# A change to a kernel

A Trainium2 kernel in Tile. Each change is traced through the code before it is run; then its result is given, and at the end why.

## The inputs

From the reference program:

~~~python
D_MODEL = 1024
BATCH = 1
SEQ = 512
DEPTH = 2
N_MEM = 256
RMS_EPS = 1e-6
N_SUBNORMS = 6
ML_HEADS = 4
ML_QK_DIM = D_MODEL // 2 // ML_HEADS
ML_V_DIM = D_MODEL // ML_HEADS
ML_CHUNK = 64
ML_GATE_CAP = 15.0
ML_IN_WIDTH = 2 * ML_HEADS * ML_QK_DIM + 2 * D_MODEL + 2 * ML_HEADS
SB_HEADS = 16
SB_HEAD_DIM = D_MODEL // SB_HEADS
SB_BLOCK = 128
XA_HEADS = 4
XA_HEAD_DIM = D_MODEL // XA_HEADS
D_FF = -(-8 * D_MODEL // (3 * 256)) * 256
N_ML_LAYERS = (DEPTH + 1) // 2
N_SB_LAYERS = DEPTH // 2
DEPTH_2 = 1
N_META = 16
HGRN_HEAD_V = 128
HGRN_WIDTH = D_MODEL // 2
HGRN_HEADS = HGRN_WIDTH // HGRN_HEAD_V
HGRN_EXPAND = 128
HGRN_KDIM = HGRN_HEADS * HGRN_EXPAND
CHUNK = 64
POOL_WINDOWS = (2, 4, 8, 16)
POOL_GROUPS = len(POOL_WINDOWS)
POOL_WIDTH = D_MODEL // 2
POOL_GROUP_DIM = POOL_WIDTH // POOL_GROUPS
D_FF_2 = 2816
CONV_WIDTH = 3
EPS = 1e-6
LOG_FLOOR = 1e-30
SPLITS = (HGRN_KDIM, HGRN_KDIM, HGRN_WIDTH, HGRN_WIDTH, POOL_WIDTH, D_MODEL, D_MODEL)
def setup_inputs(seed=0):
    out = dict(first_inputs(seed))
    for name, value in second_inputs(seed + 1).items():
        if name != "x":
            out[name + "_2"] = value
    return out
def setup_inputs(seed=0):
    import zlib
    import numpy as np
    out = dict(_drawn_inputs(seed))
    spreads = {}
    factors = {'ml_head_gain': 2.762,
     'meta_tokens_2': 2.862,
     'mix_norm_post_2': 3.044,
     'hgrn_out_norm_2': 5.481,
     'pool_scale_2': 4.024,
     'ffn_norm_post_2': 3.34,
     'ffn_conv_b_2': 8.0}
    for name, (base, spread) in spreads.items():
        noise = np.random.default_rng([zlib.crc32(name.encode()), seed]).standard_normal(out[name].shape)
        drawn = base * np.exp(spread * noise) if base else spread * noise
        out[name] = __import__('jax').numpy.asarray(drawn.astype(out[name].dtype))
    for name, factor in factors.items():
        out[name] = (out[name] * factor).astype(out[name].dtype)
    return out
~~~

## The kernel

This version passes the check below. Parts that the changes do not touch are left out, as marked.

~~~python
from collections import deque
from contextlib import ExitStack
import concourse.bass as bass
import concourse.tile as tile
from concourse import mybir
from concourse.masks import make_identity
from concourse._compat import with_exitstack
dt = mybir.dt
F32 = dt.float32
F32R = dt.float32r
BF16 = dt.bfloat16
U32 = dt.uint32
# ... lines 13 to 16 left out
P = 128
D = 1024
KC = D // P
S = 512
NM = 16
T = NM + S
EPS = 1e-6
FF = 2816
FC = FF // P
PH = ((0, 2), (2, 4), (4, 6), (6, 8), (8, 11))
HA = (16, 272)
HB = (272, 528)
SLOT = 1056
TABLES = {
# ... lines 31 to 40 left out
    def free(self):
        self.k.free_slots[self.cls].append(self.i)
class K:
    def __init__(self, ctx, tc, I, out, dbg=None):
        self.tc, self.nc, self.I, self.out = tc, tc.nc, I, out
        self.dbg_out = dbg or {}
        nc = self.nc
        self.V, self.A, self.G, self.E = nc.vector, nc.scalar, nc.gpsimd, nc.tensor
        self.cp = ctx.enter_context(tc.tile_pool(name="cp", bufs=1))
# ... lines 50 to 55 left out
        self.banks = {}
        self.xT = self.cp.tile([P, KC, T], F32, tag="xT", name="xT")
        self.HN = self.cp.tile([P, KC, 2, T], F32R, tag="HN", name="HN")
# ... lines 59 to 72 left out
    def S(self, dtype=F32, cls="A", name="s"):
        s = Slot(self, cls)
        s.i = self.free_slots[cls].popleft()
        s.t = self.sp.tile([P, SLOT], dtype, tag=s.i, name=self.nm(name))
        return s
    def set_banks(self, mm, at, o=0):
# ... lines 79 to 84 stand in the diff
        return self.pp.tile([P, 512], F32, tag=f"b{i}", name=self.nm("ps"))
    def tmp(self, tag, shape, dtype=F32, bufs=2):
        return self.np_.tile([P] + list(shape), dtype, tag=tag, name=self.nm(tag), bufs=bufs)
# ... lines 88 to 90 left out
    def act(self, out, in_, func, **kw):
        st = TABLES.get(func)
        if st is not None and st != self.table:
            p = self.A.preload_act_table_set(st).ins
            for i in self.table_users:
                self.after(p, i)
            self.table, self.table_load, self.table_users = st, p, []
        r = self.A.activation(out, in_, func, **kw)
        if st is not None:
            self.after(r.ins, self.table_load)
            self.table_users.append(r.ins)
        return r
    def after(self, ins, prev):
        self.tc.add_manual_dep(
            ins,
            prev.name,
            mybir.DependencyInfo(mybir.DependencyClass.NoSync, mybir.DependencyReason.DATA),
            reason="table order",
        )
    def mm3(self, ps, l, r, start, stop):
        (lh, ll), (rh, rl) = l, r
        mm = self.E.matmul
        mm(ps, lh, rh, start=start, stop=False)
        mm(ps, lh, rl, start=False, stop=False)
        mm(ps, ll, rh, start=False, stop=stop)
    def loadw(self, src, k0, nk, c0, ncol):
        raw = self.S(F32, "W", "wr")
        hi = self.S(F32R, "W", "wh")
# ... lines 119 to 126 left out
    def wpair(self, src, c0, ncol=256, kr=(0, KC), base=0):
        per = max(1, 1024 // ncol)
        nk = kr[1] - kr[0]
        parts = -(-nk // per)
        step = -(-nk // parts)
        ks, slots = [], []
        for k0 in range(kr[0], kr[1], step):
            a, b = self.loadw(src, k0, min(step, kr[1] - k0), c0, ncol)
            ks += a
            slots += b
        return [(h, l) for _, h, l in ks], slots
    def lin(self, w, j, act, rng, evac, ncol=P):
        ps = self.B()[:, : rng[1] - rng[0]]
        n = len(w)
        for k in range(n):
            h, l = w[k]
            c = slice(j * P, j * P + P)
            a = act(k)
            self.mm3(ps, (h[:, c], l[:, c]), (a[0][:, rng[0] : rng[1]], a[1][:, rng[0] : rng[1]]), k == 0, k == n - 1)
        evac(ps)
    def linN(self, w, act, t0, tn, evac):
        ncol = w[0][0].shape[-1]
        ps = self.B()[:tn, :ncol]
        n = len(w)
        for k in range(n):
            a = act(k)
            self.mm3(ps, (a[0][:, t0 : t0 + tn], a[1][:, t0 : t0 + tn]), w[k], k == 0, k == n - 1)
        evac(ps)
# ... lines 155 to 230 stand in the diff
        full = [(rngs[0][0], rngs[1][1])] if rngs[1][1] - rngs[0][0] <= 512 else rngs
        for p in range(nf):
            w, sl = ws(p * 256)
# ... lines 234 to 238 left out
        rest = [ws(p * 256) for p in range(nf, 4)]
        nxt = None
        for hi_, rng in enumerate(rngs):
            for p in range(nf, 4):
                w, sl = rest[p - nf]
                for j in range(2):
                    self.lin(w, j, act, rng, evac(2 * p + j, rng))
                if hi_ == 1:
                    for s in sl:
# ... lines 248 to 255 stand in the diff
    def consts(self):
        V, A, G, nc = self.V, self.A, self.G, self.nc
        c = lambda name, shape, d=F32: self.cp.tile(shape, d, tag=name, name=name)
        self.ident = c("ident", [P, P])
# ... lines 260 to 262 left out
        self.eps = c("eps", [P, 1])
        V.memset(self.eps, EPS)
        gn = c("gn", [P, 256])
        I = self.I
# ... lines 267 to 270 left out
        rows2 = [
            I[n].rearrange("l (c p) -> (l c) p", p=P)
            for n in ("ffn_norm_pre_2", "ffn_norm_post_2", "pool_scale_2", "hgrn_out_norm_2", "hgrn_lower_bounds_2")
        ]
# ... lines 275 to 281 stand in the diff
            for a in rr:
                nc.scalar.dma_start(st[r0 : r0 + a.shape[0]], a)
# ... lines 284 to 289 left out
        self.g_norm = lambda l, i: g((l * 6 + i) * 8)
        self.g_mem, self.g_head, self.g_mixpre, self.g_mixpost = g(96), g(104), g(112), g(120)
        self.g_fpre, self.g_fpost, self.g_pool, self.g_onorm, self.g_lb = g(128), g(136), g(144), g(148), g(152)
        self.g_cw = lambda w: g(156 + w * FC)
        self.g_cb = g(156 + 3 * FC)
    def load_x(self):
        I, nc = self.I, self.nc
        sl = []
        for ti in range(4):
# ... lines 299 to 312 stand in the diff
        raw = []
        for m in range(2):
# ... lines 315 to 317 left out
            ss = self.tmp("st1", [8], bufs=4)
# ... lines 319 to 329 left out
        for c in range(0, KC, 2):
            o = self.S(F32R, "A", "memT")
            ps = self.B("mm")
            for i in range(2):
                for m in range(2):
# ... lines 335 to 341 stand in the diff
        for s in raw:
            s.free()
        return out
    def kv_begin(self, layer):
        return self.memn(), self.wpair(self.I["xa_w_kv"][layer], 0)
    def kv(self, layer, begun=None):
        mt, w0 = begun or self.kv_begin(layer)
        W = self.I["xa_w_kv"][layer]
# ... lines 350 to 368 left out
    def xattn(self, layer, first):
        nc, V, A, E = self.nc, self.V, self.A, self.E
        kT, v = self.kvt
        W = self.I["xa_w_q"][layer]
        qs = {}
# ... lines 374 to 380 stand in the diff
            for h in range(nfst):
# ... lines 382 to 388 left out
        def att(h):
            qv = qs[h].t[:, :1024].rearrange("p (c t) -> p c t", c=2)
            pT = [self.B("at") for _ in range(2)]
            for tp in range(2):
# ... lines 393 to 403 left out
                        )
# ... lines 405 to 411 stand in the diff
                for i in range(2):
                    ti = tp * 2 + i
                    V.tensor_scalar_mul(e[:, i], e[:, i], st[:, 6 + i : 7 + i])
# ... lines 415 to 437 left out
                att(h - 1)
# ... lines 439 to 450 stand in the diff
                    actf(w, n, j, rng, *hid(n))
# ... lines 452 to 454 left out
        ys = [self.S(F32, "A", "y") for _ in range(4)]
        def down(ph):
            k0, k1 = 2 * PH[ph][0], 2 * PH[ph][1]
# ... lines 458 to 464 stand in the diff
                    for rng in one(down_rngs):
                        d = ys[p].t.rearrange("p (c t) -> p c t", c=2)[:, j, rng[0] : rng[1]]
                        if ph == 0:
                            self.lin(w, j, act, rng, lambda ps: self.A.copy(d, ps))
                        else:
# ... lines 470 to 484 stand in the diff
            if p == PH[done][1]:
                down(done)
                done += 1
# ... lines 488 to 499 stand in the diff
        self.lin(w[1][0], j, self.hn, rng, up)
    def mlstm(self):
        nc, V, A, E = self.nc, self.V, self.A, self.E
        I = self.I
        W = I["ml_w_in"][0]
# ... lines 505 to 508 left out
        wg = self.S(F32, "A", "wg")
# ... lines 510 to 513 left out
        bg = self.tmp("st1", [8], bufs=4)
# ... lines 515 to 521 left out
        ps = self.B("at")
        for rng in (HA, HB):
            o = ps[:64, rng[0] - NM : rng[1] - NM]
            for k in range(KC):
                a = self.hn(k)
                self.mm3(o, (wgsv[:, 0, k], wgsv[:, 1, k]), (a[0][:, rng[0] : rng[1]], a[1][:, rng[0] : rng[1]]), k == 0, k == KC - 1)
        wg.free()
        wgs.free()
# ... lines 530 to 536 stand in the diff
            rngs = ((NM, T),)
            wq, s1 = self.wpair(W, h * P, ncol=P)
            wk, s2 = self.wpair(W, 512 + h * P, ncol=P)
# ... lines 540 to 549 stand in the diff
        def att(h, qk, v, og):
            q, k = qk.t[:, :512], qk.t[:, 512:1024]
            sel = self.ident[0:4, h : h + 1].to_broadcast([4, P])
# ... lines 553 to 556 left out
            for si in range(4):
                n0 = si * P
# ... lines 559 to 565 stand in the diff
                    self.act(dd[:, P:w], Mb[:, n0 + P :], AF.Exp, scale=-1.0, bias=acol[:, si, h : h + 1])
                V.tensor_mul(Ps[si], dd[:, :w], sps[:, :w])
            den = self.B("at")
            for si in range(4):
                E.matmul(den[:, si * P :], self.ones, Ps[si], start=si == 0, stop=si == 3)
            eb = self.B("at")
            E.matmul(eb, sel, em, start=True, stop=True)
            num = [self.B("at") for _ in range(2)]
# ... lines 574 to 580 stand in the diff
            hv = qk.t[:, :1024].rearrange("p (c t) -> p c t", c=2)
            for c in range(2):
                V.tensor_mul(hv[:, c], da, num[c])
            sq = pt[0].t[:, :1024].rearrange("p (c t) -> p c t", c=2)
            self.act(sq, hv, AF.Square)
            for hf in range(2):
                ts_ = slice(hf * 256, hf * 256 + 256)
# ... lines 588 to 594 stand in the diff
                    V.scalar_tensor_tensor(hv[:, c, ts_], hv[:, c, ts_], self.g_head(n), r, op0=ALU.mult, op1=ALU.mult)
            ogv = og.t[:, :1024].rearrange("p (c t) -> p c t", c=2)
# ... lines 597 to 601 left out
        for h in range(4):
            og = self.S(F32, "A", "og")
# ... lines 604 to 610 stand in the diff
        self.act(tmp[32:36], th[32:36], AF.Abs)
        self.act(tmp[32:36], tmp[32:36], AF.Exp, scale=-15.0)
# ... lines 613 to 620 left out
        gsc = self.S(F32, "A", "gsc")
# ... lines 622 to 628 stand in the diff
        V.tensor_tensor_scan(M, lf, z[0:4], 0.0, op0=ALU.max, op1=ALU.max)
        V.tensor_add(em, M, Bc)
        self.act(em, em, AF.Exp, scale=-1.0)
        acol = c("acol", [P, 4, 4])
        ps = self.B("at")
        for ti in range(4):
# ... lines 635 to 637 left out
        g2.free()
# ... lines 639 to 644 stand in the diff
            if prev:
# ... lines 646 to 649 left out
    def sb(self, first):
# ... lines 651 to 657 stand in the diff
        A.copy(mk_b, mk)
# ... lines 659 to 663 left out
        qk = {}
        def proj_v(g, w, rng):
            if g not in vp:
                vp[g] = [self.S(F32, "A", "v") for _ in range(2)]
                for s in vp[g]:
# ... lines 669 to 684 stand in the diff
            o = self.B("o")
            E.matmul(o.rearrange("p (a t) -> p a t", a=4), zb, id_b.rearrange("p (a t) -> p a t", a=1).to_broadcast([P, 4, P]), start=True, stop=False)
            for ti in range(4):
                for od in range(2):
# ... lines 689 to 694 left out
                    u = self.S(F32, "A", "u")
# ... lines 696 to 702 stand in the diff
                    at = self.B("at")[:, :n]
# ... lines 704 to 721 stand in the diff
            s.free()
        for g in range(4):
# ... lines 724 to 730 stand in the diff
            if g < 3:
                w, sl = self.wpair(W, 2 * D + (g + 1) * 256)
# ... lines 733 to 738 left out
    def mix(self, first):
        nc, V, A, E, G = self.nc, self.V, self.A, self.E, self.G
        I = self.I
        W = I["w_in_2"][0]
# ... lines 743 to 753 left out
        V.tensor_scalar(lb[:, 4:8], lb[:, 0:4], -1.0, 1.0, op0=ALU.mult, op1=ALU.add)
        mk8 = self.cp.tile([P, 7, P], dt.uint8, tag="mk8", name="mk8")
# ... lines 756 to 762 stand in the diff
# ... lines 763 to 767 left out
        def load_qf(hd):
            return [self.wpair(W, c + hd * P, ncol=P) for c in (0, 512)]
        def proj_qf(hd, w, rng):
            t0, t1 = rng
            if hd not in qks:
                qks[hd] = self.S(F32, "A", "qk")
# ... lines 774 to 783 stand in the diff
            for rng in (FA, FB):
                proj_qf(hd, w, rng)
# ... lines 786 to 797 stand in the diff
        def proj_i(pr):
# ... lines 799 to 807 stand in the diff
        qks, fsl = {}, {}
        def att(h_, og, iv, im):
# ... lines 810 to 813 left out
            V.tensor_scalar(f, f, L1, L0, op0=ALU.mult, op1=ALU.add)
            V.tensor_scalar_max(f, f, 1e-30)
# ... lines 816 to 822 stand in the diff
            self.act(tmp, tmp, AF.Ln)
# ... lines 824 to 826 left out
            acc = self.S(F32, "A", "acc")
# ... lines 828 to 903 left out
            sq = sfs.t[:, T:]
            self.act(sq, ob, AF.Square)
            for t0, t1 in (MA, FB):
# ... lines 907 to 913 stand in the diff
                V.tensor_mul(oc, oc, og.t[:, j * T + t0 : j * T + t1])
                self.split(oc, self.OT[:, h_, 0, t0:t1], self.OT[:, h_, 1, t0:t1])
# ... lines 916 to 925 left out
        def pool(pr):
            w, sl = self.wpair(W, 2048 + pr * 256)
            for j in range(2):
                g = 2 * pr + j
                wd = 2 << g
# ... lines 931 to 937 stand in the diff
                    V.tensor_add(dst[:, d:], src[:, d:], src[:, : T - d])
                    src, dst, oth, d = dst, oth, dst, 2 * d
# ... lines 940 to 943 left out
                nc.sync.dma_start(pj, I["pool_proj_2"][0, g])
                for rng in (MA, FB):
# ... lines 946 to 961 stand in the diff
# ... lines 962 to 965 left out
        for pr in range(2):
            iv, im = proj_i(pr)
# ... lines 968 to 976 left out
        for p in range(4):
            g = {}
            for gi in range(2):
                w, sl = self.wpair(W, 2560 + gi * D + p * 256)
# ... lines 981 to 987 stand in the diff
            wb, s2 = self.wpair(I["w_branch_pool_2"][0], p * 256, kr=(0, 4))
# ... lines 989 to 1004 left out
    def convglu(self, w, n, j, rng, hi, lo):
        V, A = self.V, self.A
# ... lines 1007 to 1009 left out
# ... lines 1010 to 1017 stand in the diff
            return f
        for t0, t1 in (HA, HB):
            if rng[0] <= t0 and t1 <= rng[1]:
# ... lines 1021 to 1027 stand in the diff
        self.lin(w[1][0], j, self.hn, rng, up)
        if t1 == T:
            s.free()
    def store(self, rng):
        for ti in range((rng[0] - NM) // P, (rng[1] - NM) // P):
# ... lines 1033 to 1043 left out
        ps = self.B("at")
# ... lines 1045 to 1049 left out
def model_kernel(ctx, tc, I, out, dbg=None, stop=None):
# ... lines 1051 to 1130 stand in the diff
    "mix_norm_post_2", "w_in_2", "hgrn_lower_bounds_2", "hgrn_out_norm_2", "w_branch_hgrn_2", "pool_proj_2",
    "pool_scale_2", "w_branch_pool_2", "w_out_2", "ffn_norm_pre_2", "ffn_norm_post_2", "ffn_w_gate_2",
# ... lines 1133 to 1141 left out
    arrays, I = {}, {}
# ... lines 1143 to 1145 left out
        I[name] = nc.dram_tensor(f"in_{name}_dram", a.shape, _mybir.dt.from_np(a.dtype), kind="ExternalInput").ap()
# ... lines 1147 to 1151 left out
~~~

## The check

Each version is built for the chip and then run in the instruction-level simulator with its race detector on. The run must end, and the outputs must be finite and agree with the reference within bounds. A version can fail by a data race, a semaphore race, a deadlock, NaN or inf, wrong values, a read of memory that it has not written, or a refusal by the build. The simulator fills memory that was never written with NaN and refuses most reads of bytes that still belong to an earlier tile. Tile gives a tile its slot at its first write; tiles of one tag take their slots in the order in which the code first writes them, while other ready work may be reordered; a deadlock over slots is found when the kernel is built.

## Change 1, to the kernel above

~~~diff
--- before.py
+++ after.py
@@ -79,6 +79,8 @@
         self.banks["mm"] = deque(range(mm))
         self.banks["at"] = deque(range(mm, mm + at))
         self.banks["o"] = deque(range(mm + at, mm + at + o))
+        self.banks["st"] = deque([7])
+        assert mm + at + o <= 7
     def B(self, cls="mm"):
         i = self.banks[cls].popleft()
         self.banks[cls].append(i)
@@ -155,76 +157,108 @@
     def split(self, src, hi, lo, gain=None):
         self.A.copy(hi, src)
         self.V.tensor_sub(lo, src, hi.bitcast(F32))
-    def rstd(self, ss, n, dim, out):
-        l = self.tmp("n1", [272], bufs=4)[:, :n]
-        v = self.tmp("n1", [272], bufs=4)[:, :n]
-        self.act(l, ss, AF.Ln, scale=1.0 / dim, bias=self.eps[:, 0:1])
-        self.V.tensor_scalar(v, ss, 1.0 / dim, EPS, op0=ALU.mult, op1=ALU.add)
+    def rstd(self, ss, n, dim, out, r2=None):
+        n1 = lambda: self.tmp("n1", [272], bufs=5)[:, :n]
+        V = self.V
+        l, v = n1(), n1()
+        if r2 is None:
+            self.act(l, ss, AF.Ln, scale=1.0 / dim, bias=self.eps[:, 0:1])
+            V.tensor_scalar(v, ss, 1.0 / dim, EPS, op0=ALU.mult, op1=ALU.add)
+        else:
+            V.scalar_tensor_tensor(v, ss, 1.0 / dim, r2, op0=ALU.mult, op1=ALU.mult)
+            self.act(l, v, AF.Ln, bias=self.eps[:, 0:1])
+            V.tensor_scalar_add(v, v, EPS)
         self.act(out, l, AF.Exp, scale=-0.5)
-        t = self.tmp("n1", [272], bufs=4)[:, :n]
-        self.V.tensor_mul(t, out, out)
-        self.V.scalar_tensor_tensor(t, t, -0.5, v, op0=ALU.mult, op1=ALU.mult)
-        self.V.scalar_tensor_tensor(out, t, 1.5, out, op0=ALU.add, op1=ALU.mult)
-    def prenorm(self, rng, g):
+        t = n1()
+        V.tensor_mul(t, out, out)
+        V.scalar_tensor_tensor(t, t, -0.5, v, op0=ALU.mult, op1=ALU.mult)
+        V.scalar_tensor_tensor(out, t, 1.5, out, op0=ALU.add, op1=ALU.mult)
+    def new_rb(self):
+        self.RB = self.tmp("rb", [T], bufs=2)
+    def gsplit(self, c, rng, g):
+        t0, t1 = rng
+        x = self.xT[:, c, t0:t1]
+        hi = self.HN[:, c, 0, t0:t1]
+        self.A.mul(hi, x, g(c))
+        self.V.scalar_tensor_tensor(self.HN[:, c, 1, t0:t1], x, g(c), hi.bitcast(F32), op0=ALU.mult, op1=ALU.subtract)
+    def xstat(self, rng):
         t0, t1 = rng
         n = t1 - t0
-        acc = self.tmp("n2", [2, 272], bufs=4)[:, :, :n]
+        acc = self.tmp("n2", [2, 272], bufs=3)[:, :, :n]
         for c in range(0, KC, 2):
             x = self.xT[:, c : c + 2, t0:t1]
             if c == 0:
                 self.act(acc, x, AF.Square)
             else:
-                sq = self.tmp("n2", [2, 272], bufs=4)[:, :, :n]
+                sq = self.tmp("n2", [2, 272], bufs=3)[:, :, :n]
                 self.act(sq, x, AF.Square)
                 self.V.tensor_add(acc, acc, sq)
-        ps = self.B("mm")[:, :n]
+        ps = self.B("st")[:, :n]
         for i in range(2):
             self.E.matmul(ps, self.ones, acc[:, i], start=i == 0, stop=i == 1)
-        r = self.tmp("n1", [272], bufs=4)[:, :n]
-        self.rstd(ps, n, D, r)
-        for c in range(0, KC, 2):
-            h = self.tmp("n2", [2, 272], bufs=4)[:, :, :n]
-            for i in range(2):
-                self.V.scalar_tensor_tensor(h[:, i], self.xT[:, c + i, t0:t1], g(c + i), r, op0=ALU.mult, op1=ALU.mult)
-            self.split(h, self.HN[:, c : c + 2, 0, t0:t1], self.HN[:, c : c + 2, 1, t0:t1])
-    def postnorm(self, rng, y, yacc, g):
+        self.rstd(ps, n, D, self.RB[:, t0:t1])
+    def rcols(self, t0s):
+        rc = self.tmp("rc", [8], bufs=2)
+        for i, (t0, tn) in enumerate(t0s):
+            ps = self.B("st")
+            self.E.transpose(ps[:tn, :P], self.RB[:, t0 : t0 + tn], self.ident)
+            self.V.tensor_copy(rc[:tn, i : i + 1], ps[:tn, 0:1])
+        return rc
+    def postnorm(self, rng, y, yacc, g, rpre, after):
         t0, t1 = rng
         n = t1 - t0
-        ps = self.B("mm")[:, :n]
+        V = self.V
+        n1 = lambda: self.tmp("n1", [272], bufs=5)[:, :n]
+        ps = self.B("st")[:, :n]
         self.E.matmul(ps, self.ones, yacc[:, t0:t1], start=True, stop=True)
-        r = self.tmp("n1", [272], bufs=4)[:, :n]
-        self.rstd(ps, n, D, r)
+        r = self.tmp("n1", [272], bufs=5)[:, :n]
+        if rpre is None:
+            self.rstd(ps, n, D, r)
+        else:
+            r2 = n1()
+            V.tensor_mul(r2, rpre[:, t0:t1], rpre[:, t0:t1])
+            self.rstd(ps, n, D, r, r2)
+            V.tensor_mul(r, r, rpre[:, t0:t1])
+        rb = r.rearrange("p (o t) -> p o t", o=1).to_broadcast([P, 2, n])
         for c in range(0, KC, 2):
             yc = y(c)[:, :, t0:t1]
-            for i in range(2):
-                self.V.scalar_tensor_tensor(yc[:, i], yc[:, i], g(c + i), r, op0=ALU.mult, op1=ALU.mult)
+            if rpre is None:
+                V.tensor_mul(yc, yc, rb)
+            else:
+                for i in range(2):
+                    V.scalar_tensor_tensor(yc[:, i], yc[:, i], g(c + i), r, op0=ALU.mult, op1=ALU.mult)
             x = self.xT[:, c : c + 2, t0:t1]
-            self.V.tensor_add(x, x, yc)
+            V.tensor_add(x, x, yc)
+            if after is not None:
+                for i in range(2):
+                    self.gsplit(c + i, rng, after)
     def hn(self, k):
         return self.HN[:, k, 0], self.HN[:, k, 1]
     def ot(self, k):
         return self.OT[:, k, 0], self.OT[:, k, 1]
-    def outproj(self, ws, act, gpost, after, rngs, nf=1, pre=None, yprev=None):
+    def outproj(self, ws, act, gpost, after, rngs, nf=1, pre=None, yprev=None, ext=None):
+        rpre = self.RB if yprev is not None else None
         if yprev is None:
             ys = [self.S(F32, "A", "y") for _ in range(4)]
         else:
             ys = yprev
         y = lambda c: ys[c // 2].t.rearrange("p (c t) -> p c t", c=2)
         yacc = self.tmp("yacc", [T], bufs=1)
+        last = after == self.store
         def evac(n, rng):
             def f(ps):
                 t0, t1 = rng
                 d = y(n)[:, n % 2, t0:t1]
                 src = ps
                 if yprev is None:
-                    self.A.copy(d, ps)
+                    self.A.mul(d, ps, gpost(n))
                 else:
                     self.V.tensor_add(d, d, ps)
                     src = d
                 if n == 0:
                     self.act(yacc[:, t0:t1], src, AF.Square)
                 else:
-                    sq = self.tmp("t", [528], bufs=5)[:, : t1 - t0]
+                    sq = self.tmp("t", [528], bufs=4)[:, : t1 - t0]
                     self.act(sq, src, AF.Square)
                     self.V.tensor_add(yacc[:, t0:t1], yacc[:, t0:t1], sq)
             return f
@@ -248,8 +282,19 @@
                         s.free()
             if hi_ == 0 and pre is not None:
                 nxt = pre()
-            self.postnorm(rng, y, yacc, gpost)
-            after(rng)
+            if hi_ == 0 and not last:
+                self.new_rb()
+            if last:
+                self.postnorm(rng, y, yacc, gpost, rpre, None)
+                after(rng)
+                continue
+            self.postnorm(rng, y, yacc, gpost, rpre, after)
+            if hi_ == 0 and ext is not None:
+                for c in range(KC):
+                    self.gsplit(c, (ext, rng[0]), after)
+                self.xstat((ext, rng[1]))
+            else:
+                self.xstat(rng)
         for s in ys:
             s.free()
         return nxt
@@ -275,7 +320,7 @@
         rows2.append(I["ffn_conv_w_2"].rearrange("l w (c p) -> (l w c) p", p=P))
         rows2.append(I["ffn_conv_b_2"].rearrange("l (c p) -> (l c) p", p=P))
         for i, rr in enumerate((rows, rows2)):
-            st = self.tmp("n2", [2, 272], bufs=4).rearrange("p a b -> p (a b)")[:, :P]
+            st = self.tmp("n2", [2, 272], bufs=3).rearrange("p a b -> p (a b)")[:, :P]
             if i:
                 V.memset(st[96:], 0.0)
             r0 = 0
@@ -299,14 +344,17 @@
             s = self.S(F32, "A", "xl")
             nc.sync.dma_start(s.t[:, :D], I["x"][0, ti * P : ti * P + P, :])
             sl.append(s)
+        self.new_rb()
+        g = self.g_norm(0, 0)
         for hf in range(2):
+            t0 = NM + hf * 256
             for c in range(KC):
                 ps = self.B("mm" if c % 2 else "at")
                 for i in range(2):
                     self.E.transpose(ps[:, i * P : i * P + P], sl[hf * 2 + i].t[:, c * P : c * P + P], self.ident)
-                d = self.xT[:, c, NM + hf * 256 : NM + hf * 256 + 256]
-                (self.A.copy if c % 2 else self.V.tensor_copy)(d, ps[:, :256])
-            self.prenorm((HA, HB)[hf], self.g_norm(0, 0))
+                self.V.tensor_copy(self.xT[:, c, t0 : t0 + 256], ps[:, :256])
+                self.gsplit(c, (t0, t0 + 256), g)
+            self.xstat((HA, HB)[hf])
         for s in sl:
             s.free()
     def memn(self):
@@ -335,7 +383,7 @@
                     self.E.transpose(ps[:, i * 256 + m * P : i * 256 + m * P + P], raw[m].t[:, (c + i) * P : (c + i + 1) * P], self.ident)
             ov = o.t[:, :1024].rearrange("p (c h t) -> p c h t", c=2, h=2)
             for i in range(2):
-                f = self.tmp("n2", [2, 272], bufs=4)[:, 0, :256]
+                f = self.tmp("n2", [2, 272], bufs=3)[:, 0, :256]
                 self.V.tensor_scalar_mul(f, ps[:, i * 256 : i * 256 + 256], self.g_mem(c + i))
                 self.split(f, ov[:, i, 0], ov[:, i, 1])
             out.append(o)
@@ -374,7 +422,7 @@
         def q_evac(h, j, rng):
             def f(ps):
                 qv = qs[h].t[:, :1024].rearrange("p (c t) -> p c t", c=2)
-                A.copy(qv[:, j, rng[0] - NM : rng[1] - NM], ps)
+                V.tensor_mul(qv[:, j, rng[0] - NM : rng[1] - NM], ps, self.RB[:, rng[0] : rng[1]])
             return f
         nfst = len(first)
         for rng in (HA, HB):
@@ -405,7 +453,7 @@
                 st = self.tmp("st1", [8], bufs=4)
                 V.tensor_reduce(st[:, 0:2], ps.rearrange("p (i m) -> p i m", i=2), axis=AX.X, op=ALU.max)
                 V.tensor_scalar_mul(st[:, 2:4], st[:, 0:2], -1.0 / 16)
-                e = self.tmp("t", [528], bufs=5)[:, :512].rearrange("p (i m) -> p i m", i=2)
+                e = self.tmp("t", [528], bufs=4)[:, :512].rearrange("p (i m) -> p i m", i=2)
                 for i in range(2):
                     self.act(e[:, i], ps[:, i * 256 : i * 256 + 256], AF.Exp, scale=1.0 / 16, bias=st[:, 2 + i : 3 + i], accum_out=st[:, 4 + i : 5 + i])
                 V.reciprocal(st[:, 6:8], st[:, 4:6])
@@ -439,12 +487,12 @@
         att(3)
         for s in kT + v:
             s.free()
-    def ffn(self, gu, Wd, first, actf, gpost, after, rngs, down_rngs=None, pre=None, nf=1):
+    def ffn(self, gu, Wd, first, actf, gpost, after, rngs, down_rngs=None, pre=None, nf=1, nlead=2, ext=None):
         down_rngs = down_rngs or rngs
         hid = lambda k: self.ot(k % 8)
         one = lambda r: [(r[0][0], r[1][1])] if r[1][1] - r[0][0] <= 512 else r
         def gu_pair(p):
-            w = gu(p)
+            w = gu(p, 256)
             for rng in one(rngs):
                 for j in range(2):
                     n = 2 * p + j
@@ -458,7 +506,7 @@
             ws = lambda c0: self.wpair(Wd, c0, kr=(k0, k1))
             act = lambda k: hid(k0 + k)
             if ph == len(PH) - 1:
-                return self.outproj(ws, act, gpost, after, down_rngs, nf=nf, pre=pre, yprev=ys)
+                return self.outproj(ws, act, gpost, after, down_rngs, nf=nf, pre=pre, yprev=ys, ext=ext)
             for p in range(4):
                 w, sl = ws(p * 256)
                 for j in range(2):
@@ -470,15 +518,15 @@
                             self.lin(w, j, act, rng, lambda ps: self.V.tensor_add(d, d, ps))
                 for s in sl:
                     s.free()
-        nfst = len(first)
+        first = first + [gu(n, P) for n in range(len(first), nlead)]
         for rng in rngs:
-            for p in range(nfst):
-                for j in range(2):
-                    actf(first[p], 2 * p + j, j, rng, *hid(2 * p + j))
+            for n in range(nlead):
+                actf(first[n], n, 0, rng, *hid(n))
         for w in first:
             for x in w:
                 for s in x[1]:
                     s.free()
+        nfst = nlead // 2
         done = 0
         for p in range(nfst, FC // 2):
             gu_pair(p)
@@ -488,12 +536,15 @@
         return down(len(PH) - 1)
     def swiglu_gu(self, layer):
         W = self.I["ffn_w_gate_up"][layer]
-        return lambda p: [self.wpair(W, p * 256), self.wpair(W, FF + p * 256)]
+        return lambda p, nc_: [self.wpair(W, p * nc_, nc_), self.wpair(W, FF + p * nc_, nc_)]
     def swiglu(self, w, n, j, rng, hi, lo):
         t0, t1 = rng
-        sg = self.tmp("t", [528], bufs=5)[:, : t1 - t0]
-        h = self.tmp("t", [528], bufs=5)[:, : t1 - t0]
-        self.lin(w[0][0], j, self.hn, rng, lambda ps: self.act(sg, ps, AF.Silu))
+        sg = self.tmp("t", [528], bufs=4)[:, : t1 - t0]
+        h = self.tmp("t", [528], bufs=4)[:, : t1 - t0]
+        def gate(ps):
+            self.V.tensor_mul(sg, ps, self.RB[:, t0:t1])
+            self.act(sg, sg, AF.Silu)
+        self.lin(w[0][0], j, self.hn, rng, gate)
         def up(ps):
             self.V.tensor_mul(h, sg, ps)
             self.split(h, hi[:, t0:t1], lo[:, t0:t1])
@@ -530,7 +581,8 @@
         gs = self.S(F32, "A", "gs")
         g2 = self.S(F32, "A", "g2")
         th, tmp = gs.t[:64, :512], gs.t[:64, 512:1024]
-        self.act(th, ps[:64], AF.Tanh, scale=1.0 / 15, bias=bg[:64, 1:2])
+        V.tensor_mul(th, ps[:64], self.RB[:64, NM:T])
+        self.act(th, th, AF.Tanh, scale=1.0 / 15, bias=bg[:64, 1:2])
         def proj(h):
             qk = self.S(F32, "A", "qk")
             v = self.S(F32, "A", "v")
@@ -540,10 +592,11 @@
             wv, s3 = self.wpair(W, 1024 + h * 256)
             for ri, rng in enumerate(rngs):
                 d = slice(rng[0] - NM, rng[1] - NM)
-                self.lin(wq, 0, self.hn, rng, lambda ps: A.copy(qk.t[:, d], ps))
-                self.lin(wk, 0, self.hn, rng, lambda ps: A.mul(qk.t[:, 512 + rng[0] - NM : 512 + rng[1] - NM], ps, float(P) ** -0.5))
+                self.lin(wq, 0, self.hn, rng, lambda ps: V.tensor_mul(qk.t[:, d], ps, self.RB[:, rng[0] : rng[1]]))
+                self.lin(wk, 0, self.hn, rng, lambda ps: V.scalar_tensor_tensor(
+                    qk.t[:, 512 + rng[0] - NM : 512 + rng[1] - NM], ps, float(P) ** -0.5, self.RB[:, rng[0] : rng[1]], op0=ALU.mult, op1=ALU.mult))
                 for ti in range((rng[0] - NM) // P, (rng[1] - NM) // P):
-                    self.linN(wv, self.hn, NM + ti * P, P, lambda ps: A.copy(v.t[:, ti * 256 : ti * 256 + 256], ps))
+                    self.linN(wv, self.hn, NM + ti * P, P, lambda ps: A.mul(v.t[:, ti * 256 : ti * 256 + 256], ps, rc[:, ti : ti + 1]))
             for s in s1 + s2 + s3:
                 s.free()
             return qk, v
@@ -559,7 +612,7 @@
                 w = 512 - n0
                 sps = self.B("at")
                 E.matmul(sps[:, :w], k[:, n0 : n0 + P], q[:, n0:], start=True, stop=True)
-                dd = self.tmp("t", [528], bufs=5)
+                dd = self.tmp("t", [528], bufs=4)
                 V.scalar_tensor_tensor(dd[:, :P], Mb[:, n0 : n0 + P], acol[:, si, h : h + 1], mask, op0=ALU.subtract, op1=ALU.max)
                 self.act(dd[:, :P], dd[:, :P], AF.Exp, scale=-1.0)
                 if w > P:
@@ -574,7 +627,7 @@
             for c in range(2):
                 for si in range(4):
                     E.matmul(num[c][:, si * P :], v.t[:, si * 256 + c * P : si * 256 + c * P + P], Ps[si], start=si == 0, stop=si == 3)
-            da = self.tmp("t", [528], bufs=5)[:, :512]
+            da = self.tmp("t", [528], bufs=4)[:, :512]
             self.act(da, den, AF.Abs)
             V.tensor_max(da, da, eb)
             V.reciprocal(da, da)
@@ -588,7 +641,7 @@
                 ss = self.B("at")[:, :256]
                 for c in range(2):
                     E.matmul(ss, self.ones, sq[:, c, ts_], start=c == 0, stop=c == 1)
-                r = self.tmp("n1", [272], bufs=4)[:, :256]
+                r = self.tmp("n1", [272], bufs=5)[:, :256]
                 self.rstd(ss, 256, 256, r)
                 for c in range(2):
                     n = 2 * h + c
@@ -604,7 +657,11 @@
             wo, s4 = self.wpair(W, 2048 + h * 256)
             for rng in (HA, HB) if h == 0 else ((NM, T),):
                 for j in range(2):
-                    self.lin(wo, j, self.hn, rng, lambda ps: self.act(og.t[:, j * 512 + rng[0] - NM : j * 512 + rng[1] - NM], ps, AF.Sigmoid))
+                    d = og.t[:, j * 512 + rng[0] - NM : j * 512 + rng[1] - NM]
+                    def oe(ps):
+                        V.tensor_mul(d, ps, self.RB[:, rng[0] : rng[1]])
+                        self.act(d, d, AF.Sigmoid)
+                    self.lin(wo, j, self.hn, rng, oe)
             for s in s4:
                 s.free()
             ogs.append(og)
@@ -622,7 +679,7 @@
         lf, Bc = gsb.t[0:4, :512], gsb.t[0:4, 512:1024]
         M, em = gsc.t[0:4, :512], gsc.t[0:4, 512:1024]
         A.copy(lf, l[32:36])
-        z = self.tmp("t", [528], bufs=5)[:, :512]
+        z = self.tmp("t", [528], bufs=4)[:, :512]
         V.memset(z[0:4], 0.0)
         V.tensor_tensor_scan(Bc, lf, z[0:4], 0.0, op0=ALU.add, op1=ALU.add)
         V.scalar_tensor_tensor(lf, th[0:4], 15.0, Bc, op0=ALU.mult, op1=ALU.subtract)
@@ -639,6 +696,7 @@
         gsb.free()
         self.dbg("a", lf)
         self.dbg("M", M)
+        rc = self.rcols([(NM + i * P, P) for i in range(4)])
         prev = None
         for h in range(4):
             cur = (*proj(h), ogs[h])
@@ -651,7 +709,7 @@
         nc, V, A, E, G = self.nc, self.V, self.A, self.E, self.G
         W = self.I["sb_w_qkv"][0]
         c_ = lambda name, shape, d=F32: self.cp.tile(shape, d, tag=name, name=name)
-        mk = self.tmp("t", [528], bufs=5)[:, :P]
+        mk = self.tmp("t", [528], bufs=4)[:, :P]
         V.memset(mk, 0.0)
         G.affine_select(out=mk, in_=mk, pattern=[[-1, P]], compare_op=ALU.is_ge, fill=-30000.0, base=-1, channel_multiplier=1)
         mk_b = c_("mk_b", [P, P], BF16)
@@ -669,16 +727,15 @@
                     G.memset(s.t[:, :768].rearrange("p (a x) -> p a x", x=192)[:, :, 64:128], 0.0)
             for ti in range((rng[0] - NM) // P, (rng[1] - NM) // P):
                 dst = vp[g][ti // 2].t[:, (ti % 2) * 384 : (ti % 2) * 384 + 384].rearrange("p (a x y) -> p a x y", a=2, y=64)[:, :, 0::2, :]
-                self.linN(w, self.hn, NM + ti * P, P, lambda ps: A.copy(dst, ps.rearrange("p (a x y) -> p a x y", a=2, y=64)))
-        def proj_qk(g, wq, wk, rng):
-            for j in range(2):
-                p = 2 * g + j
-                if p not in qk:
-                    qk[p] = self.S(F32, "A", "qk")
-                s = qk[p].t
-                d = slice(rng[0] - NM, rng[1] - NM)
-                self.lin(wq, j, self.hn, rng, lambda ps: A.mul(s[:, d], ps, 0.125))
-                self.lin(wk, j, self.hn, rng, lambda ps: A.copy(s[:, 512 + rng[0] - NM : 512 + rng[1] - NM], ps))
+                self.linN(w, self.hn, NM + ti * P, P, lambda ps: A.mul(dst, ps.rearrange("p (a x y) -> p a x y", a=2, y=64), rc[:, ti : ti + 1]))
+        def proj_qk(p, wq, wk, j, rng):
+            if p not in qk:
+                qk[p] = self.S(F32, "A", "qk")
+            s = qk[p].t
+            d = slice(rng[0] - NM, rng[1] - NM)
+            r = self.RB[:, rng[0] : rng[1]]
+            self.lin(wq, j, self.hn, rng, lambda ps: V.scalar_tensor_tensor(s[:, d], ps, 0.125, r, op0=ALU.mult, op1=ALU.mult))
+            self.lin(wk, j, self.hn, rng, lambda ps: V.tensor_mul(s[:, 512 + rng[0] - NM : 512 + rng[1] - NM], ps, r))
         def att(g, j):
             p = 2 * g + j
             q, k = qk[p].t[:, :512], qk[p].t[:, 512:1024]
@@ -696,7 +753,7 @@
                     b, nb = u.t[:, :n], u.t[:, 512 : 512 + n]
                     self.act(b, z, AF.Sigmoid)
                     self.act(nb, z, AF.Sigmoid, scale=-1.0)
-                    rest = self.tmp("t", [528], bufs=5)
+                    rest = self.tmp("t", [528], bufs=4)
                     V.memset(rest[:, n : n + 1], 1.0)
                     V.tensor_tensor_scan(rest[:, :n][:, ::-1], nb[:, ::-1], nb[:, ::-1], 1.0, op0=ALU.mult, op1=ALU.min)
                     V.tensor_mul(b, b, rest[:, 1 : n + 1])
@@ -704,18 +761,22 @@
                     for si in range(ti + 1):
                         E.transpose(at[:, si * P : si * P + P], b[:, si * P : si * P + P], self.ident)
                     u.free()
-                    ab = self.tmp("t", [528], bufs=5)[:, :n]
+                    ab = self.tmp("t", [528], bufs=4)[:, :n]
                     A.copy(ab, at)
                     for si in range(ti + 1):
                         vt = vp[g][si // 2].t[:, (si % 2) * 384 + j * 192 + 64 * od :][:, :P]
                         E.matmul(o[:, tt], vt, ab[:, si * P : si * P + P], start=False, stop=ti == 3 and od == 1 and si == ti)
             self.split(o, self.OT[:, p, 0, NM:T], self.OT[:, p, 1, NM:T])
             qk[p].free()
+        first = first + [[self.wpair(W, c + P, P) for c in (0, D)]]
         for rng in (HA, HB):
-            proj_qk(0, first[0][0], first[1][0], rng)
+            for p in range(2):
+                proj_qk(p, first[p][0][0], first[p][1][0], 0, rng)
         for x in first:
-            for s in x[1]:
-                s.free()
+            for y in x:
+                for s in y[1]:
+                    s.free()
+        rc = self.rcols([(NM + i * P, P) for i in range(4)])
         w, sl = self.wpair(W, 2 * D)
         proj_v(0, w, (NM, T))
         for s in sl:
@@ -724,7 +785,8 @@
             if g < 3:
                 wq, s1 = self.wpair(W, (g + 1) * 256)
                 wk, s2 = self.wpair(W, D + (g + 1) * 256)
-                proj_qk(g + 1, wq, wk, (NM, T))
+                for j in range(2):
+                    proj_qk(2 * g + 2 + j, wq, wk, j, (NM, T))
                 for s in s1 + s2:
                     s.free()
             att(g, 0)
@@ -756,7 +818,7 @@
         mk = []
         for li in range(7):
             h = 1 << li
-            m = self.tmp("t", [528], bufs=5)[:, :P]
+            m = self.tmp("t", [528], bufs=4)[:, :P]
             G.memset(m, 0.0)
             r = m.rearrange("p (b a h) -> p b a h", a=2, h=h)[:, :, 1, :]
             nb = P // (2 * h)
@@ -774,10 +836,12 @@
                 if hd % 2 == 0:
                     fsl[hd // 2] = self.S(F32, "A", "fs")
             q, f = qks[hd].t, fsl[hd // 2].t[:, (hd % 2) * T : (hd % 2) * T + T]
-            self.lin(w[0][0], 0, self.hn, rng, lambda ps: A.copy(q[:, t0:t1], ps))
+            r = self.RB[:, t0:t1]
+            self.lin(w[0][0], 0, self.hn, rng, lambda ps: V.tensor_mul(q[:, t0:t1], ps, r))
             def fe(ps):
-                self.act(f[:, t0:t1], ps, AF.Sigmoid)
-                self.act(q[:, T + t0 : T + t1], ps, AF.Sigmoid, scale=-1.0)
+                V.tensor_mul(f[:, t0:t1], ps, r)
+                self.act(q[:, T + t0 : T + t1], f[:, t0:t1], AF.Sigmoid, scale=-1.0)
+                self.act(f[:, t0:t1], f[:, t0:t1], AF.Sigmoid)
             self.lin(w[1][0], 0, self.hn, rng, fe)
         def full_qf(hd):
             w = load_qf(hd)
@@ -786,12 +850,17 @@
             for x in w:
                 for s in x[1]:
                     s.free()
+        def sig(d, rng):
+            def f(ps):
+                V.tensor_mul(d, ps, self.RB[:, rng[0] : rng[1]])
+                self.act(d, d, AF.Sigmoid)
+            return f
         def proj_og(pr):
             og = self.S(F32, "A", "og")
             w, sl = self.wpair(W, 1536 + pr * 256)
             for j in range(2):
                 for rng in (MA, FB):
-                    self.lin(w, j, self.hn, rng, lambda ps: self.act(og.t[:, j * T + rng[0] : j * T + rng[1]], ps, AF.Sigmoid))
+                    self.lin(w, j, self.hn, rng, sig(og.t[:, j * T + rng[0] : j * T + rng[1]], rng))
             for s in sl:
                 s.free()
             return og
@@ -799,9 +868,9 @@
             iv = self.S(F32, "A", "iv")
             im = self.tmp("im", [256], bufs=2)
             w, sl = self.wpair(W, 1024 + pr * 256)
-            self.linN(w, self.hn, 0, NM, lambda ps: A.copy(im[:NM], ps))
+            self.linN(w, self.hn, 0, NM, lambda ps: A.mul(im[:NM], ps, rc[:NM, 4:5]))
             for ti in range(4):
-                self.linN(w, self.hn, NM + ti * P, P, lambda ps: A.copy(iv.t[:, ti * 256 : ti * 256 + 256], ps))
+                self.linN(w, self.hn, NM + ti * P, P, lambda ps: A.mul(iv.t[:, ti * 256 : ti * 256 + 256], ps, rc[:, ti : ti + 1]))
             for s in sl:
                 s.free()
             return iv, im
@@ -816,7 +885,7 @@
             V.tensor_scalar_mul(k, k, L1)
             sfs = self.S(F32, "A", "sf")
             sf, lf = sfs.t[:, :T], sfs.t[:, T:]
-            tmp = self.tmp("t", [528], bufs=5)
+            tmp = self.tmp("t", [528], bufs=4)
             V.tensor_scalar_max(lf, f, 2.0**-40)
             self.act(lf, lf, AF.Ln)
             V.tensor_scalar(tmp, f, 2.0**40, 1.0, op0=ALU.mult, op1=ALU.min)
@@ -907,7 +976,7 @@
                 n = t1 - t0
                 ss = self.B("at")[:, :n]
                 E.matmul(ss, self.ones, sq[:, t0:t1], start=True, stop=True)
-                r = self.tmp("n1", [272], bufs=4)[:, :n]
+                r = self.tmp("n1", [272], bufs=5)[:, :n]
                 self.rstd(ss, n, P, r)
                 oc = ob[:, t0:t1]
                 V.scalar_tensor_tensor(oc, oc, self.g_onorm(h_), r, op0=ALU.mult, op1=ALU.mult)
@@ -931,7 +1000,7 @@
                 sl2 = [self.S(F32, "A", "pl") for _ in range(2)]
                 a, b, c = sl2[0].t[:, :T], sl2[0].t[:, T:], sl2[1].t[:, :T]
                 for rng in (FA, FB):
-                    self.lin(w, j, self.hn, rng, lambda ps: A.copy(a[:, rng[0] : rng[1]], ps))
+                    self.lin(w, j, self.hn, rng, lambda ps: V.tensor_mul(a[:, rng[0] : rng[1]], ps, self.RB[:, rng[0] : rng[1]]))
                 src, dst, oth, d = a, b, c, 1
                 while d < wd:
                     V.tensor_copy(dst[:, :d], src[:, :d])
@@ -946,16 +1015,18 @@
                     t0, t1 = rng
                     ps = self.B("at")[:, : t1 - t0]
                     E.matmul(ps, pj, dst[:, t0:t1], start=True, stop=True)
-                    f = self.tmp("t", [528], bufs=5)[:, : t1 - t0]
+                    f = self.tmp("t", [528], bufs=4)[:, : t1 - t0]
                     A.mul(f, ps, self.g_pool(g))
                     self.split(f, self.OT[:, 4 + g, 0, t0:t1], self.OT[:, 4 + g, 1, t0:t1])
                 for s in sl2:
                     s.free()
             for s in sl:
                 s.free()
+        first = first + load_qf(1)
         for rng in (FA, FB):
             for hd in range(2):
                 proj_qf(hd, first[2 * hd : 2 * hd + 2], rng)
+        rc = self.rcols([(NM + i * P, P) for i in range(4)] + [(0, NM)])
         for x in first:
             for s in x[1]:
                 s.free()
@@ -981,7 +1052,7 @@
                 g[gi] = self.S(F32, "A", "sg")
                 for j in range(2):
                     for rng in (MA, FB):
-                        self.lin(w, j, self.hn, rng, lambda ps: self.act(g[gi].t[:, j * T + rng[0] : j * T + rng[1]], ps, AF.Sigmoid))
+                        self.lin(w, j, self.hn, rng, sig(g[gi].t[:, j * T + rng[0] : j * T + rng[1]], rng))
                 for s in sl:
                     s.free()
             wa, s1 = self.wpair(I["w_branch_hgrn_2"][0], p * 256, kr=(0, 4))
@@ -1010,8 +1081,8 @@
         x, y = s.t[:, :T], s.t[:, T:]
         def gate(t0, t1, g0):
             def f(ps):
-                A.copy(x[:, g0:t1], ps)
-                self.act(y[:, t0:t1], ps[:, t0 - g0 :], AF.Identity, scale=self.g_cw(2)(n), bias=self.g_cb(n))
+                V.tensor_mul(x[:, g0:t1], ps, self.RB[:, g0:t1])
+                self.act(y[:, t0:t1], x[:, t0:t1], AF.Identity, scale=self.g_cw(2)(n), bias=self.g_cb(n))
                 for d in (1, 2):
                     V.scalar_tensor_tensor(y[:, t0:t1], x[:, t0 - d : t1 - d], self.g_cw(2 - d)(n), y[:, t0:t1], op0=ALU.mult, op1=ALU.add)
                 self.act(y[:, t0:t1], y[:, t0:t1], AF.Gelu_apprx_tanh)
@@ -1021,7 +1092,7 @@
                 g0 = t0 - 2 if t0 == NM else t0
                 self.lin(w[0][0], j, self.hn, (g0, t1), gate(t0, t1, g0))
         t0, t1 = rng
-        h = self.tmp("t", [528], bufs=5)[:, : t1 - t0]
+        h = self.tmp("t", [528], bufs=4)[:, : t1 - t0]
         def up(ps):
             V.tensor_mul(h, y[:, t0:t1], ps)
             self.split(h, hi[:, t0:t1], lo[:, t0:t1])
@@ -1051,80 +1122,62 @@
     k = K(ctx, tc, I, out, dbg)
     halves = (HA, HB)
     k.partition(11, 11)
-    k.set_banks(4, 4)
+    k.set_banks(4, 3)
     k.consts()
     k.load_x()
     k.load_meta()
-    k.set_banks(3, 5)
+    k.set_banks(3, 4)
     k.mlstm()
     k.dbg("ml", k.OT[:, :, :, NM:].bitcast(F32))
     for l in range(2):
         if l == 1:
-            k.set_banks(3, 4, 1)
+            k.set_banks(2, 4, 1)
             k.weights(11)
             k.sb(first)
         if stop == f"mix{l}":
             return
-        k.set_banks(5, 3)
+        k.set_banks(6, 1)
         k.weights(10)
         wo = I["ml_w_out"][0] if l == 0 else I["sb_w_out"][0]
         begun = k.outproj(
-            lambda c0: k.wpair(wo, c0),
-            k.ot,
-            k.g_norm(l, 1),
-            lambda rng: k.prenorm(rng, k.g_norm(l, 2)),
-            halves,
-            nf=4,
-            pre=lambda: k.kv_begin(l),
+            lambda c0: k.wpair(wo, c0), k.ot, k.g_norm(l, 1), k.g_norm(l, 2), halves, nf=4, pre=lambda: k.kv_begin(l)
         )
         k.dbg(f"x{l}1", k.xT)
         k.kv(l, begun)
-        k.set_banks(3, 5)
+        k.set_banks(3, 4)
         k.weights(12)
         k.xattn(l, [])
         gu = k.swiglu_gu(l)
-        k.set_banks(5, 3)
+        k.set_banks(6, 1)
         k.weights(18)
         first = k.outproj(
-            lambda c0: k.wpair(I["xa_w_o"][l], c0),
-            k.ot,
-            k.g_norm(l, 3),
-            lambda rng: k.prenorm(rng, k.g_norm(l, 4)),
-            halves,
-            nf=2,
-            pre=lambda: [gu(0)],
+            lambda c0: k.wpair(I["xa_w_o"][l], c0), k.ot, k.g_norm(l, 3), k.g_norm(l, 4), halves, nf=1, pre=lambda: [gu(0, P)]
         )
         k.dbg(f"x{l}2", k.xT)
         if l == 0:
             wn = I["sb_w_qkv"][0]
-            pre = lambda: [k.wpair(wn, 0), k.wpair(wn, D)]
-            aft = lambda rng: k.prenorm(rng, k.g_norm(1, 0))
+            pre = lambda: [[k.wpair(wn, c, P) for c in (0, D)]]
+            aft, ext = k.g_norm(1, 0), None
         else:
             wn = I["w_in_2"][0]
-            pre = lambda: [k.wpair(wn, c, ncol=P) for c in (0, 512, P, 512 + P)]
-            aft = lambda rng: k.prenorm((0, 272) if rng is HA else rng, k.g_mixpre)
-        first = k.ffn(gu, I["ffn_w_down"][l], first, k.swiglu, k.g_norm(l, 5), aft, halves, pre=pre, nf=2)
+            pre = lambda: [k.wpair(wn, c, P) for c in (0, 512)]
+            aft, ext = k.g_mixpre, 0
+        first = k.ffn(
+            gu, I["ffn_w_down"][l], first, k.swiglu, k.g_norm(l, 5), aft, halves, pre=pre, nf=1, nlead=4, ext=ext
+        )
         k.dbg(f"x{l}3", k.xT)
-    k.set_banks(3, 5)
+    k.set_banks(3, 4)
     k.weights(12)
     k.mix(first)
-    k.set_banks(5, 3)
+    k.set_banks(6, 1)
     k.weights(18)
-    wg = lambda p: [k.wpair(I["ffn_w_gate_2"][0], p * 256), k.wpair(I["ffn_w_up_2"][0], p * 256)]
+    wg = lambda p, nc_: [k.wpair(I["ffn_w_gate_2"][0], p * nc_, nc_), k.wpair(I["ffn_w_up_2"][0], p * nc_, nc_)]
     m2 = ((14, 272), HB)
-    first = k.outproj(
-        lambda c0: k.wpair(I["w_out_2"][0], c0),
-        k.hn,
-        k.g_mixpost,
-        lambda rng: k.prenorm(rng, k.g_fpre),
-        m2,
-        nf=2,
-        pre=lambda: [wg(0)],
-    )
+    first = k.outproj(lambda c0: k.wpair(I["w_out_2"][0], c0), k.hn, k.g_mixpost, k.g_fpre, m2, nf=1, pre=lambda: [wg(0, P)])
     k.dbg("x4", k.xT)
     k.gates = {}
     k.weights(14)
-    k.ffn(wg, I["ffn_w_down_2"][0], first, k.convglu, k.g_fpost, k.store, halves, nf=2)
+    k.ffn(wg, I["ffn_w_down_2"][0], first, k.convglu, k.g_fpost, k.store, halves, nf=2, nlead=2)
 _INS = [
     "x", "mem", "mem_norm_gain", "norm_gains", "ml_w_in", "ml_b_gate", "ml_head_gain", "ml_w_out", "sb_w_qkv",
     "sb_w_out", "xa_w_q", "xa_w_kv", "xa_w_o", "ffn_w_gate_up", "ffn_w_down", "meta_tokens_2", "mix_norm_pre_2",
~~~

### Trace

1. The diff in order.
- `set_banks`: adds class "st" on bank 7 and an assert that the others total at most 7.
- `rstd`: optional `r2`; tag n1 goes from 4 to 5 bufs.
- `new_rb`, `gsplit`, `xstat`, `rcols`: replace `prenorm`; new tags rb (2 of [528] F32) and rc (2 of [8]); n2 goes from 4 to 3.
- `postnorm` and `outproj`: `rpre`, gain folded at evacuation, `ext`.
- Tag t goes from 5 to 4 bufs everywhere.
- `xattn`, `swiglu`, `mlstm`, `sb`, `mix`, `convglu`: evacuations multiply by `RB` or `rc`; `load_x` calls `gsplit` and `xstat`; in `ffn` the leading FFN weights become 128 columns wide.
- `model_kernel`: banks (4,3), (3,4), (2,4,1), (6,1); `nf`, `nlead` and `ext` change.

2. Algebra of the deferred norm. HN now holds g·x, and `RB` holds the rstd of x, equal on all partitions because `self.ones` sums over them. Linear outputs need one factor r. Query, key, value, gate and sigmoid inputs all get `RB` or `rc`. The up branches in `swiglu` and `convglu` do not: `V.tensor_mul(h, sg, ps)`. Is the missing r restored? The down output is then y/r. `postnorm` forms `v = ss/D * r2`, adds EPS, and ends with `V.tensor_mul(r, r, rpre[...])`, giving y·r·rstd(r·y). That is exact. The Ln takes v with bias eps before `V.tensor_scalar_add(v, v, EPS)`, so both use v+eps once.

3. Which `RB` is `rpre`? `rpre = self.RB if yprev is not None` is taken before `new_rb()` at `hi_ == 0`, so it stays the FFN's own input statistic. With two rb slots, the third tile needs one of the first two released. In the FFN outproj the old and new are live, and the one before was last read in `xattn`. No wait is circular.

4. For `yprev is None`, `A.mul(d, ps, gpost(n))` writes the gained value while the square reads `src = ps`, the ungained one. `postnorm` then multiplies by the broadcast r only. Gain is applied once. With `yprev`, gain comes in `scalar_tensor_tensor`. `last = after == self.store` compares bound methods of one object by equality, so it is true only for the final FFN.

5. Coverage of `RB`. `load_x` writes 16:272 and 272:528; `mlstm` reads 16:528. After layer 1, `ext=0`: `gsplit` fills HN 0:16, then `xstat((0, 272))` writes 0:272 with n = 272, the n2 width exactly. `mix` reads from 0 and `rcols` reads (0,16). For m2, `xstat` covers 14:272 and `convglu` reads from g0 = 14. Every read is after a write.

6. `rcols`: transposing [128,tn] gives ps[:tn,:128]; column 0 goes to `rc[:tn, i]`. The fp32 output in PSUM is legal. `rc` is assigned before the first `proj(h)`, `proj_v` and `proj_i` call; the earlier `og` work uses `RB`. Each vector op has one PSUM input; the Trainium skill's PSUM page says a second one would read as zeros. That case does not arise.

7. n1 tiles used in `postnorm` with `rpre`: r2, v, l, r, t make 5 of 5. In `xstat`, l, v, t beside r make 4. n2: acc and sq make 2 of 3. t: every user is in the diff; at most sg+h, or dd tiles released after each `Ps` product. No tag needs more than it has.

8. Banks in `mlstm.att`, now 4 "at". If `Mb`, whose lines are left out, is an "at" tile in bank a, sps for si = 0, 1, 2 take b, c, d, and si = 3 comes back to a while `Mb` still has a read in the code after that matmul. Is this a cycle? The read is `V.scalar_tensor_tensor(dd[:, :P], Mb[:, n0 : n0 + P], ...)`; it does not need sps. At si = 3, w = 128, so `if w > P` is skipped. VectorE reads `Mb`, the bank releases, the matmul follows, then `V.tensor_mul(Ps[si], ...)`. The order exists. den, eb, num0, num1 then take b, c, d, a: four live in four banks, and ss waits for den, which `da` has consumed. It closes.

9. Banks in `xattn`: two pT and two ps make 4. The next allocation reuses pT0's bank, whose consumers are among the lines left out. In `mix.att` the move from 5 to 4 also meets left-out lines. `sb` keeps at = 4, with mm = 2, o = 6, st = 7. For (6,1), the printed users in those phases draw on mm, which is 6. Nothing printed shows an excess.

10. Weight slots. A 256-wide wpair over 8 chunks is two loads of 4, so 4 held slots if a load returns two; a 128-wide one is one load, 2 slots. `outproj` with nf=1: rest 3·4 = 12, pre 2·2 = 4, total 16 of 18. The old version held 8+8 = 16. `ffn` with nlead=4: 4·4 = 16 of 18. `sb`: 4+4 = 8 of 11. `mix`: 8 of 12. The last FFN: 8 of 14, and two `gates` slots as before. A temporary third slot per load still fits.

11. Indices. `gu(n, P)` takes columns n·128 and calls `actf(first[n], n, 0, ...)`. `nfst = nlead // 2` is 2, so p = 2 meets `PH[0][1] == 2` and `down(0)` reads hidden 0 to 3, all written. In `sb`, `first[p][0][0]` is Q at p·128 and `first[p][1][0]` is K at D+p·128. In `mix`, `load_qf(1)` gives columns 128 and 640, the same as the old list.

12. In-place hazards. `fe` writes f, reads it for sigmoid(-f) into q, then overwrites f; the code order is right. The w_out_2 projection reads HN 272:528 in its second half while the first half's `gsplit` writes 14:272: disjoint.

13. Space in bytes per partition: rb +4224, rc +64, n1 +1088, n2 −2176, t −2112, a net of +1088. Large parts: slots 92928, xT 16896, HN 33792, OT 33792 if it has HN's shape, t 8448, n2 6528, n1 5440, yacc 2112, rb 4224, im 2048, st1 256, rc 64: 206528 of about 212992. Constants seen (ident 512, ones 512, gn 1024, mk8 896, mk_b 256 and smaller ones) take a few KiB. The rest is left out, so the total cannot be formed; growth is small.

14. Weighing. No printed line gives a fault. The riskiest new access is bank a at si = 3 in `mlstm.att`, closed by the `dd` read being independent of sps. The residual risk is a bank or slot deadlock in `mix.att` or `xattn`, then space. The forecast is a pass.

Verdict before the run: it passes the check (chance of passing: 75 in 100).

### Result

The version passed the check.

## Why change 1 passed

A near version read memory that it had not written, or went out of bounds:

~~~text
RuntimeError: Attempt to read data for sbuf tensor HN_68 (id: 7) accessed memory that's partially uninitialized
~~~

From that version to this one:

~~~diff
--- before.py
+++ after.py
@@ -290,5 +290,5 @@
                 continue
             self.postnorm(rng, y, yacc, gpost, rpre, after)
-            if hi_ == 0 and ext:
+            if hi_ == 0 and ext is not None:
                 for c in range(KC):
                     self.gsplit(c, (ext, rng[0]), after)
~~~

The easiest place to break is the meta columns 0 to 15 before `mix`. Layer 1's FFN passes `aft, ext = k.g_mixpre, 0`. Its halves start at 16, so in `outproj` only this branch reaches the first sixteen columns: `self.gsplit(c, (ext, rng[0]), after)` writes both HN planes at 0:16 and `self.xstat((ext, rng[1]))` writes `RB` at 0:272. The guard is `if hi_ == 0 and ext is not None:`.

The near version tested `ext` for truth. In Python 0 is false, so it took `self.xstat(rng)` with 16:272, and nothing printed had written HN 0:16. The message names an HN tensor as partially uninitialized, which fits. The read is likely one of mix's first projections, since `linN(w, self.hn, 0, NM, ...)` reads those columns and `FA`, whose definition is left out, very likely starts at 0; the message does not name the reader. `RB` 0:16 would also have been unwritten; no run shows that read. Layer 0 passes None, so both tests agree there.

The deferred factor holds too: the up branches omit r, and `postnorm` restores it through `r2` and the last `V.tensor_mul(r, r, rpre[:, t0:t1])`, with `rpre` taken before `new_rb()`. That the branch must separate 0 from None comes from the code.

On a chip. No chip run of this version is shown, and a pass in the simulator leaves that open.

The trace in hindsight. The forecast was right. Step 5 decided it: with `ext=0` it followed `gsplit` to HN 0:16 and `xstat((0, 272))`, though without remarking that the guard must let 0 through. Step 7 is false in "In `xstat`, l, v, t beside r make 4": `xstat` passes `self.RB[:, t0:t1]` as the output, so it uses 3 n1 tiles; the 5 used in `postnorm` stands. Step 9 is false where it says that the printed users in the (6,1) phases draw on mm: `postnorm` and `xstat` take `self.B("st")`, the single bank 7, which the trace never counts. Steps 8, 9, 10 and 13 rested partly on left-out lines: the class of `Mb`, bank readers in `xattn` and `mix.att`, slots per load, and constants. The pass settles that slots, banks and space suffice for this build.

To carry over. When an optional start index replaces a fixed range in a norm or split, check that the value 0 takes the branch meant for it, and that every column a later projection reads, meta columns included, is written there.
